# Gated token mixing, feed-forward layers and banded attention with sinks

A Trainium2 kernel in raw Bass, and a series of changes to it. Each change is traced through the code, then its result is given.

The kernel runs gated token mixing, two feed-forward layers and banded attention over 1024 tokens; the attention has four key groups of eight query blocks each. Most matrix operands are split into a rounded upper part, written by the scalar engine, and a remainder, written by the vector engine or gpsimd, so that TensorE can accumulate several products in PSUM. In the attention loop TensorE writes logits to banks 0 and 1, the vector engine adds the bias to them in `lg` and takes their maximum, the scalar engine exponentiates, gpsimd normalises, and TensorE transposes the result and multiplies it by the values. Every engine runs its own program with its own `Count` objects, and semaphores alone order the engines against each other. `Count` turns a block index into the semaphore value to await, both in unrolled code and inside a `Fori` loop.

## The inputs

The reference program's inputs, by name, type and shape:

~~~text
x: float32 [1, 1024, 1024]
a_norm: float32 [1, 1024]
a_w_in: float32 [1, 1024, 2048]
a_v_norm: float32 [1, 1024]
a_w_s: float32 [1, 8, 128, 128]
a_b_s: float32 [1, 8, 128]
a_w_out: float32 [1, 1024, 1024]
f_norm: float32 [2, 1024]
f_w_in: float32 [2, 1024, 5632]
f_conv_w: float32 [2, 3, 5632]
f_conv_b: float32 [2, 5632]
f_w_out: float32 [2, 2816, 1024]
kv_norm: float32 [1024]
w_kv: float32 [1024, 512]
k_norm: float32 [64]
b_norm: float32 [1, 1024]
b_w_q: float32 [1, 1024, 1024]
b_q_norm: float32 [1, 64]
b_sinks: float32 [1, 16]
b_w_o: float32 [1, 1024, 1024]
~~~

## The kernel

This version passes the check below. Parts that the changes do not touch are left out, as marked.

~~~python
from contextlib import ExitStack
import concourse.bass as bass
from concourse import mybir
P = 128
D = 1024
T = 1024
KT = D // P
NCH = T // P
HALF = T // 2
HD = 64
NKV = 4
QPK = 4
FF = 2816
FT = FF // P
PAIRS = FT // 2
HB = 1024
RING = 3
EPS = 1e-6
MASKED = 1e30
ALU = mybir.AluOpType
ACT = mybir.ActivationFunctionType
F32 = mybir.dt.float32
F32R = mybir.dt.float32r
AX_X = mybir.AxisListType.X
COL_A_NORM = 0
COL_F_NORM = COL_A_NORM + KT
COL_KV_NORM = COL_F_NORM + 2 * KT
COL_B_NORM = COL_KV_NORM + KT
COL_A_V = COL_B_NORM + KT
COL_QG = COL_A_V + KT
COL_KG = COL_QG + 1
COL_SINK = COL_KG + 1
COL_CONV = COL_SINK + 16
N_PARAM = COL_CONV + 2 * 4 * 2 * FT
FFN_SLOTS = (0, 2, 1)
R_BANK = (3, 6)
LOADS_BEFORE_KV = 3 * KT // 2 + 2 * FT // 2
ADDED = (0, 14, 30, 44)
OUTS_A = 2 * KT
OUTS_F = OUTS_A + PAIRS * 2 * KT
COLS_ALL = (D + 2 * NKV * HD + D) // 512
TILES_A = KT // 2
BANKS_B = [OUTS_F // 4 + NKV * KT] * 2 + [OUTS_F // 4] * 2
BANKS_ALL = [n + PAIRS * KT // 2 for n in BANKS_B]
def step_outs(n):
    o = (2 * n + 4) % (2 * KT)
    return [(o // KT, o % KT), (o // KT, o % KT + 1)]
class Count:
    def __init__(self, start=0):
        self.start, self.n, self.i, self.stride, self.first = start, 0, None, 0, 0
    def add(self, k=1):
        self.n += k
        return self.now()
    def now(self, off=0):
        v = self.start + self.n + off
        return v if self.i is None else self.i * self.stride + v
    def some(self):
        return self.i is not None or self.start + self.n > 0
    def enter(self, i, stride, first=0):
        self.start, self.n = self.start + self.n - first * stride, 0
        self.i, self.stride, self.first = i, stride, first
    def leave(self, trips):
        assert self.n == self.stride, (self.n, self.stride)
        self.start += self.stride * (trips + self.first)
        self.n, self.i = 0, None
def build(nc, x_t, w_av, w_au, w_ao, w_f_in, w_f_out, w_kv, w_q, w_o, w_s, b_s, params, out_t):
    ctx = ExitStack()
    with ctx:
        def sem(name):
            return ctx.enter_context(nc.semaphore(name))
        def sb(name, shape, dt, where=None):
            return (where or ctx).enter_context(nc.sbuf_tensor(name, shape, dt))
# ... lines 73 to 128 left out
        banks = ctx.enter_context(nc.psum_tensor("banks", [P, 8, HALF], F32))
        def flat(b0, n):
            return banks[:, b0:b0 + n, :].rearrange("p b t -> p (b t)")
        def twice(ap):
            return ap.unsqueeze(2).broadcast_to([P, ap.shape[1], 2, HD])
# ... lines 134 to 212 left out
        def _(sp):
# ... lines 214 to 236 left out
            def pairs(w, n):
                def body(i):
                    load(0, w[i * 2])
                    load(1, w[i * 2 + 1])
                looped(n[0], n[1], body, (1, 1, 0))
            pairs(w_av, (1, 3))
            pairs(w_au, (0, 4))
            pairs(w_ao, (0, 4))
            def ffn(layer):
                gate = layer * 2 * FT
                up = gate + FT
# ... lines 248 to 268 left out
            for half in range(2):
                tok = slice(half * HALF, (half + 1) * HALF)
                for dt in range(KT):
                    o = half * KT + dt
                    sp.wait_ge(out_free[o % 4], BANKS_ALL[o % 4] - 3 + o // 4)
                    sp.dma_start(out_t[dt * P:(dt + 1) * P, tok], xT[:, dt, tok]).then_inc(out_stored, 16)
            sp.wait_ge(out_stored, 16 * 2 * KT)
        @block.gpsimd
        def _(pool):
            nc.gpsimd.memset(ones[:, :], 1.0).then_inc(ones_done, 1)
            nc.gpsimd.memset(ident[:, :], 0.0).then_inc(consts_done, 1)
            pool.wait_ge(consts_done, 1)
            nc.gpsimd.affine_select(out=ident[:, :], in_=ident[:, :], compare_op=ALU.not_equal, fill=1.0,
                                    base=0, pattern=[[-1, P]], channel_multiplier=1).then_inc(consts_done, 1)
            for s in range(2):
                pool.sem_inc(cols_free[s], 1)
            pool.wait_ge(ws_landed, 16)
            w_in = ug[:, 0, :].rearrange("p (g t) -> p g t", g=8)
            nc.gpsimd.affine_select(out=w_in, in_=w_in, compare_op=ALU.is_ge, fill=0.0, base=0,
                                    pattern=[[0, 8], [1, P]], channel_multiplier=-1).then_inc(consts_done, 1)
            hh = Count()
            def h_odd(h_hi, h_lo):
                for half in range(2):
                    tok = slice(half * HALF, (half + 1) * HALF)
                    for k in range(1, KT, 2):
                        pool.wait_ge(h_hi_done, hh.add(2))
                        nc.gpsimd.tensor_tensor(h_lo[:, k, tok], h_f[:, 1, :], h_hi[:, k, tok].bitcast(F32),
                                                ALU.subtract).then_inc(h_ready[1], 1)
            h_odd(h_hi_a, h_lo_a)
            h_odd(h_hi_f, h_lo_f)
            use = [Count(LOADS_BEFORE_KV), Count(LOADS_BEFORE_KV)]
            def gains(col):
                for s in range(2):
                    w = w_raw[:, s, :].rearrange("p (k c) -> p k c", k=4)
                    pool.wait_ge(w_landed[s], use[s].add() * 16)
                    nc.gpsimd.tensor_tensor(w, w, par[:, col + 4 * s:col + 4 * s + 4].unsqueeze(2)
                                            .broadcast_to([P, 4, 256]), ALU.mult).then_inc(w_scaled[s], 1)
# ... lines 306 to 314 left out
            for s in range(2):
                pool.wait_ge(w_landed[s], use[s].add() * 16)
                pool.sem_inc(w_scaled[s], 1)
            pool.wait_ge(cols_free[0], 1 + COLS_ALL)
            pool.wait_ge(cols_free[1], 1 + COLS_ALL)
            nc.gpsimd.iota(dist[:, :, :], pattern=[[-P, 2], [-1, P]], base=P, channel_multiplier=1,
                           allow_small_or_imprecise_dtypes=True).then_inc(consts_done, 1)
            pool.wait_ge(consts_done, 4)
            nc.gpsimd.affine_select(out=dist[:, 0, :], in_=dist[:, 0, :], compare_op=ALU.is_gt, fill=MASKED,
                                    base=0, pattern=[[1, P]], channel_multiplier=-1).then_inc(consts_done, 1)
            nc.gpsimd.affine_select(out=dist[:, 1, :], in_=dist[:, 1, :], compare_op=ALU.is_ge, fill=MASKED,
                                    base=0, pattern=[[-1, P]], channel_multiplier=1).then_inc(consts_done, 1)
            for h in range(NKV * QPK):
                last = nc.gpsimd.memset(slopes[:, h:h + 1], -(2.0 ** (-8.0 * (h + 1) / (NKV * QPK))))
            last.then_inc(consts_done, 1)
            blk = Count()
            def probabilities(n):
                b0 = 1 if n == 0 else 0
                pool.wait_ge(den_done, blk.add())
                p = lg[:, n % 2, :, b0:2, :].rearrange("p h b s -> p h (b s)")
                nc.gpsimd.tensor_tensor(p, p, small[:, 4 + n % 2, 16:20].unsqueeze(2)
                                        .broadcast_to([P, QPK, P * (2 - b0)]), ALU.mult).then_inc(p_done, 1)
            with pool.Fori(0, NKV) as j:
                blk.enter(j, NCH)
                for n in range(NCH):
                    probabilities(n)
                blk.leave(NKV)
            h_odd(h_hi_f, h_lo_f)
        @block.scalar
        def _(act):
            use = [Count() for _ in range(RING)]
            def split(slot, landed=w_landed, by=16):
                act.wait_ge(landed[slot], use[slot].add() * by)
                nc.scalar.activation(w_hi[:, slot, :], w_raw[:, slot, :], ACT.Copy).then_inc(w_hi_done[slot], 1)
            def split_scaled(slot):
                act.wait_ge(w_scaled[slot], use[slot].add() - LOADS_BEFORE_KV)
                nc.scalar.activation(w_hi[:, slot, :], w_raw[:, slot, :], ACT.Copy).then_inc(w_hi_done[slot], 1)
            def square(norm, half, k):
                j = 7 * half + k - 1
# ... lines 354 to 357 left out
            def root(norm, half):
                c = slice(4 * half, 4 * half + 4)
                act.wait_ge(rec_done, 2 * norm + half + 1)
                nc.scalar.activation(small[:, 2, c], small[:, 3, c], ACT.Sqrt).then_inc(root_done, 1)
            def h_upper(norm, half, k, h_hi):
                act.wait_ge(h_f32, 16 * norm + 8 * half + k + 1)
                nc.scalar.activation(h_hi[:, k, half * HALF:(half + 1) * HALF], h_f[:, k % 2, :],
                                     ACT.Copy).then_inc(h_hi_done, 1)
            def norm_halves(norm, h_hi, ready, mid, late):
# ... lines 367 to 381 left out
                for k in range(KT):
                    h_upper(norm, 1, k, h_hi)
            def loop(first, trips, counts, body):
                with act.Fori(first, first + trips) as i:
                    for c, st in counts:
                        c.enter(i, st, first)
                    body(i)
                    for c, st in counts:
                        c.leave(trips)
            def x_ready(half, k):
                if k == 0:
                    act.wait_ge(x_landed[half], 16 * KT)
# ... lines 394 to 399 left out
            def split_pair(s, split):
                act.wait_ge(cols_half, halves.add())
                split(0)
                act.wait_ge(cols_full[s], cols[s].add())
                split(1)
# ... lines 405 to 412 left out
            act.wait_ge(vr_rec, 1)
            nc.scalar.activation(small[:, 2, 0:NCH], small[:, 3, 0:NCH], ACT.Sqrt).then_inc(vr_root, 1)
            tiles = [Count(), Count()]
            g_n = Count()
            def vn_upper(n):
                act.wait_ge(vf_done, n)
                nc.scalar.activation(vn_hi[:, :, :], nrm[:, 0, :].rearrange("p (n c) -> p n c", c=P),
                                     ACT.Copy).then_inc(vn_hi_done, 1)
# ... lines 421 to 426 left out
            def mixed(g):
                act.wait_ge(mix_full, g_n.add())
                nc.scalar.activation(nrm[:, 1, :].rearrange("p (n t) -> p n t", t=P),
                                     flat(4, 4).rearrange("p (n t) -> p n t", t=2 * P)[:, :, P:2 * P],
                                     ACT.Copy, scale=par[:, bass.ds(g + COL_A_V, 1)]).then_inc(mix_gain, 1)
            vn_upper(1)
            gate(0, None)
            def u_step(g, s):
                mixed(g)
                vn_upper(g_n.now(1))
                gate(1 - s, g_n.now())
            def u_body(i):
                u_step(i * 2, 0)
                u_step(i * 2 + 1, 1)
            loop(0, 3, [(use[0], 1), (use[1], 1), (tiles[0], 1), (tiles[1], 1), (g_n, 2)], u_body)
            u_step(6, 0)
            def y_upper(g):
                act.wait_ge(y_done, g + 1)
                nc.scalar.activation(h_hi_a[:, bass.ds(g, 1), :].rearrange("p a (n t) -> p (a n) t", t=P),
                                     v_sb[:, :, bass.ds(g * P, P)], ACT.Copy).then_inc(y_hi_done, 1)
            y_upper(0)
            y_upper(1)
# ... lines 449 to 478 left out
                def gate_tap(s, i):
                    if silus.some():
                        act.wait_ge(prod_done, silus.now(-s))
                    tap(s, g_sb[:, s, :], i * 2 + s)
                def silu(s):
                    act.wait_ge(tile_free[s], tiles[s].now())
                    nc.scalar.activation(g_sb[:, s, :], g_sb[:, s, :], ACT.Silu).then_inc(silu_done, 1)
                    silus.add()
                def up_tap(s, i):
                    tap(s, u_sb[:, s, :], i * 2 + (s + FT))
                def product_upper(s):
                    act.wait_ge(prod_done, hi_n.add())
                    nc.scalar.activation(c_hi_f[:, s, :], u_sb[:, s, :], ACT.Copy).then_inc(c_hi_done, 1)
# ... lines 492 to 527 left out
            def f_ready(half, k):
                act.wait_ge(out_free[k % 4], OUTS_F // 4 - 4 + 2 * half + k // 4 + 1)
            def kv_late():
                act.wait_ge(out_full[3], OUTS_F // 4)
                split_scaled(1)
            norm_halves(2, h_hi_b, f_ready, lambda: split_scaled(0), kv_late)
            heads = Count()
            def head_squares(s):
                if heads.some():
                    act.wait_ge(hms_done, heads.now())
                nc.scalar.activation(nrm[:, 0:2, :].rearrange("p a n -> p (a n)"), flat(4 * s, 4),
                                     ACT.Square).then_inc(hsq_done, 1)
            def head_root():
                act.wait_ge(hms_done, heads.add())
                nc.scalar.activation(small[:, 2, :], small[:, 3, :], ACT.Sqrt).then_inc(hroot, 1)
            split_pair(0, split_scaled)
            head_squares(0)
# ... lines 545 to 548 left out
            def q_body(i):
                for s in range(2):
                    split_pair(s, split_scaled)
                    head_squares(s)
                    head_root()
# ... lines 554 to 559 left out
            act.wait_ge(gain_ready, 1)
            def q_upper(j, n):
                nc.scalar.activation(q2[:, :, 0, :],
                                     q_sb[:, bass.ds(j, 1), n, :].rearrange("p a (h d) -> p (a h) d", d=HD),
                                     ACT.Copy).then_inc(q2_hi_done, 1)
            def q_copy(off):
                act.wait_ge(qT_full, blk.now(off))
                nc.scalar.activation(qT[:, :, :].rearrange("p h t -> p (h t)"), flat(6, 1),
                                     ACT.Copy).then_inc(qT_done, 1)
            def p_upper(m):
                st = slice(1 if m == 0 else 0, 2)
                act.wait_ge(pT_full, blk.now(-1))
                nc.scalar.activation(pT_hi[:, st, :], banks[:, 2 + st.start:4, :],
                                     ACT.Copy).then_inc(pT_hi_done, 1)
            def o_upper(m):
                act.wait_ge(o_full, blk.now(-1))
                o_ps = banks[:, 7, :].rearrange("p (m e t) -> p m e t", m=2, e=2)
                for e in range(2):
                    last = nc.scalar.activation(o_hi[e * HD:(e + 1) * HD, :, m * P:(m + 1) * P],
                                                o_ps[e * HD:(e + 1) * HD, :, e, :], ACT.Copy)
                last.then_inc(o_hi_done, 1)
            def v_upper(j, part):
                t = slice(4 * part, 4 * part + 4)
                nc.scalar.activation(vd_hi[:, t, :, :], twice(vv_sb[:, t, bass.ds(j * HD, HD)]),
                                     ACT.Copy).then_inc(vd_hi_done, 1)
            def core(j, first):
                nc.scalar.activation(kdup[:, :, :, :], twice(k_sb[:, :, bass.ds(j * HD, HD)]),
                                     ACT.Copy).then_inc(kdup_done, 1)
                q_upper(j, 0)
                if not first:
                    p_upper(6)
                act.wait_ge(kT_full, grp.add())
                nc.scalar.activation(kT_hi[:, :], flat(0, 2), ACT.Copy,
                                     scale=small[:, 5, 0:1]).then_inc(kT_hi_done, 1)
                q_copy(1)
                v_upper(j, 0)
                q_upper(j, 1)
                if not first:
                    o_upper(6)
                for n in range(NCH):
                    old = n >= 2 or (n == 1 and not first)
                    if n and old:
                        p_upper((n - 2) % NCH)
                    act.wait_ge(negm_done, blk.now(1))
                    b0 = 1 if n == 0 else 0
                    for h in range(QPK):
                        nc.scalar.activation(lg[:, n % 2, h, b0:2, :], lg[:, n % 2, h, b0:2, :], ACT.Exp,
                                             bias=small[:, 6, h:h + 1], accum_out=small[:, 7, h:h + 1])
                    nc.scalar.activation(small[:, 7, 4:8], small[:, 6, 4:8], ACT.Exp).then_inc(exp_done, 1)
                    if n + 1 < NCH:
                        q_copy(2)
                    if n + 2 < NCH:
                        q_upper(j, n + 2)
                    if n and old:
                        o_upper((n - 2) % NCH)
                    if n == 1:
                        v_upper(j, 1)
                    if not first:
                        if n < 6:
                            o_outs.add()
                        if n == 4:
                            act.wait_ge(out_full[1], o_outs.now(-1))
                            split(0)
                        if n == 6:
                            act.wait_ge(out_full[1], o_outs.now())
                            split(1)
                    if n >= 6:
                        o_outs.add()
                    blk.add()
# ... lines 629 to 636 left out
            def b_ready(half, k):
                act.wait_ge(out_free[k % 2], BANKS_B[0] - KT + 4 * half + k // 2 + 1)
            def f_late():
                act.wait_ge(out_full[1], BANKS_B[1] - 2)
                split(0)
# ... lines 642 to 644 left out
        def _(dve):
            use = [Count() for _ in range(RING)]
            steps = Count()
            def link(ins):
                ins.then_inc(dve_step, 1)
                dve.wait_ge(dve_step, steps.add())
            def split(slot):
                dve.wait_ge(w_hi_done[slot], use[slot].add())
                nc.vector.tensor_tensor(w_lo[:, slot, :], w_raw[:, slot, :], w_hi[:, slot, :].bitcast(F32),
                                        ALU.subtract).then_inc(w_ready[slot], 1)
            def refine(r, root, mean, tmp):
                link(nc.vector.tensor_tensor(tmp, root, root, ALU.mult))
# ... lines 657 to 667 left out
            def mean_square(norm, half):
                c = slice(4 * half, 4 * half + 4)
                dve.wait_ge(ms_full, 2 * norm + half + 1)
                link(nc.vector.tensor_scalar(small[:, 1, c], banks[:, R_BANK[half], 0:4], 1.0 / D, EPS,
                                             ALU.mult, ALU.add))
                nc.vector.reciprocal(small[:, 3, c], small[:, 1, c]).then_inc(rec_done, 1)
            def diagonals(norm, half):
                c = slice(4 * half, 4 * half + 4)
# ... lines 676 to 694 left out
            def h_lower(norm, half, k, h_hi, h_lo):
                tok = slice(half * HALF, (half + 1) * HALF)
                dve.wait_ge(h_hi_done, 16 * norm + 8 * half + k + 1)
                nc.vector.tensor_tensor(h_lo[:, k, tok], h_f[:, 0, :], h_hi[:, k, tok].bitcast(F32),
                                        ALU.subtract).then_inc(h_ready[0], 1)
            def h_tiles(norm, half, h_hi, h_lo, gain):
                for k in range(KT):
                    h_scaled(norm, half, k, gain)
                    if k % 2:
                        h_lower(norm, half, k - 1, h_hi, h_lo)
# ... lines 705 to 730 left out
            def loop(first, trips, counts, body):
                with dve.Fori(first, first + trips) as i:
                    for c, st in counts:
                        c.enter(i, st, first)
                    body(i)
                    for c, st in counts:
                        c.leave(trips)
            outs = [Count() for _ in range(4)]
            def add_out(b, dt, half):
                dve.wait_ge(out_full[b], outs[b].add())
                x = xT[:, bass.ds(dt, 1), half * HALF:(half + 1) * HALF].rearrange("p a t -> p (a t)")
                nc.vector.tensor_tensor(x, banks[:, 4 + b, :], x, ALU.add).then_inc(out_free[b], 1)
            def add_pair_outs(dh):
                for d in range(4):
                    for half in range(2):
                        add_out((2 * d + half) % 4, 4 * dh + d, half)
            def nothing(*_):
                pass
# ... lines 749 to 752 left out
            nc.vector.tensor_tensor(wst[:, :, 1, :], ug[:, 0, :].rearrange("p (g t) -> p g t", g=8),
                                    wst[:, :, 0, :].bitcast(F32), ALU.subtract).then_inc(ws_ready, 1)
            cols = [Count(1), Count(1)]
            v_sq = nrm[:, 0:2, :].rearrange("p a (n c) -> p (a n) c", c=256)
# ... lines 757 to 768 left out
            link(nc.vector.tensor_scalar(small[:, 1, 0:NCH], small[:, 1, 0:NCH], 1.0 / D, EPS, ALU.mult, ALU.add))
            nc.vector.reciprocal(small[:, 3, 0:NCH], small[:, 1, 0:NCH]).then_inc(vr_rec, 1)
            dve.wait_ge(vr_root, 1)
            refine(small[:, 2, 0:NCH], small[:, 2, 0:NCH], small[:, 1, 0:NCH], small[:, 3, 0:NCH])
            g_n = Count()
            dve.wait_ge(bs_landed, 16)
            def normalised(g, n):
# ... lines 776 to 780 left out
                nc.vector.tensor_tensor(vn_lo[:, :, :], vf, vn_hi[:, :, :].bitcast(F32),
                                        ALU.subtract).then_inc(vn_ready, 1)
            def mixed(g, s):
                dve.wait_ge(mix_gain, g_n.add())
# ... lines 785 to 797 left out
            def u_step(g, s):
                mixed(g, s)
                normalised(g + 1, g_n.now(1))
                split(1 - s)
                tiles[1 - s].add()
            def u_body(i):
                u_step(i * 2, 0)
                u_step(i * 2 + 1, 1)
            loop(0, 3, [(use[0], 1), (use[1], 1), (g_n, 2), (steps, 2), (tiles[0], 1), (tiles[1], 1)], u_body)
            u_step(6, 0)
            def y_lower(g):
                dve.wait_ge(y_hi_done, g + 1)
                nc.vector.tensor_tensor(h_lo_a[:, bass.ds(g, 1), :].rearrange("p a (n t) -> p (a n) t", t=P),
                                        v_sb[:, :, bass.ds(g * P, P)],
                                        h_hi_a[:, bass.ds(g, 1), :].rearrange("p a (n t) -> p (a n) t", t=P)
                                        .bitcast(F32), ALU.subtract).then_inc(y_ready, 1)
            y_lower(0)
            y_lower(1)
# ... lines 816 to 840 left out
            def ffn(layer):
# ... lines 842 to 851 left out
                def gate_taps(s, i):
                    taps(s, g_sb[:, s, :], i * 2 + s)
                def product(s, i):
                    taps(s, u_sb[:, s, :], i * 2 + (s + FT))
                    dve.wait_ge(tile_free[s], tap_n[s].now(TILES_A))
                    dve.wait_ge(silu_done, hi_n.add())
                    nc.vector.tensor_tensor(u_sb[:, s, :], u_sb[:, s, :], g_sb[:, s, :],
                                            ALU.mult).then_inc(prod_done, 1)
                def product_lower(s):
                    dve.wait_ge(c_hi_done, lo_n.add())
                    nc.vector.tensor_tensor(c_lo_f[:, s, :], u_sb[:, s, :], c_hi_f[:, s, :].bitcast(F32),
                                            ALU.subtract).then_inc(c_ready, 1)
                if layer:
                    split(s2)
                gate_taps(0, 0)
                split(s0)
                gate_taps(1, 0)
                def body(i):
                    split(s1)
                    product(0, i - 1)
                    split(s2)
                    product_lower(0)
                    product(1, i - 1)
# ... lines 875 to 895 left out
            def head_norm(s, dst):
# ... lines 897 to 901 left out
                link(nc.vector.tensor_scalar(small[:, 1, :], small[:, 1, :], 1.0 / HD, EPS, ALU.mult, ALU.add))
                nc.vector.reciprocal(small[:, 3, :], small[:, 1, :]).then_inc(hms_done, 1)
                dve.wait_ge(hroot, n)
                refine(small[:, 2, :], small[:, 2, :], small[:, 1, :], small[:, 3, :])
# ... lines 906 to 920 left out
            nc.vector.scalar_tensor_tensor(out=small[:, 5, 0:1], in0=par[:, COL_QG:COL_QG + 1],
                                           scalar=float(HD) ** -0.5, in1=par[:, COL_KG:COL_KG + 1],
                                           op0=ALU.mult, op1=ALU.mult).then_inc(gain_ready, 1)
            dve.wait_ge(gain_ready, 1)
            dve.wait_ge(consts_done, 7)
            blk, grp = Count(), Count()
            sinks = small[:, 5, 4:8]
            top, negm, sink_arg = small[:, 4, 0:4], small[:, 6, 0:4], small[:, 6, 4:8]
            sums, sink_exp = small[:, 7, 0:4], small[:, 7, 4:8]
            def q_lower(j, n, off):
                dve.wait_ge(q2_hi_done, blk.now(off))
                nc.vector.tensor_tensor(q2[:, :, 1, :],
                                        q_sb[:, bass.ds(j, 1), n, :].rearrange("p a (h d) -> p (a h) d", d=HD),
                                        q2[:, :, 0, :].bitcast(F32), ALU.subtract).then_inc(q2_ready, 1)
            def p_lower(m):
                st = slice(1 if m == 0 else 0, 2)
                dve.wait_ge(pT_hi_done, blk.now(-1))
                nc.vector.tensor_tensor(pT_lo[:, st, :], banks[:, 2 + st.start:4, :],
                                        pT_hi[:, st, :].bitcast(F32), ALU.subtract).then_inc(pT_ready, 1)
            def o_lower(m):
                dve.wait_ge(o_hi_done, blk.now(-1))
                o_ps = banks[:, 7, :].rearrange("p (m e t) -> p m e t", m=2, e=2)
                for e in range(2):
                    part = slice(e * HD, (e + 1) * HD)
                    last = nc.vector.tensor_tensor(o_lo[part, :, m * P:(m + 1) * P], o_ps[part, :, e, :],
                                                   o_hi[part, :, m * P:(m + 1) * P].bitcast(F32), ALU.subtract)
                last.then_inc(o_ready, 1)
            def v_lower(j, part, n):
                t = slice(4 * part, 4 * part + 4)
                dve.wait_ge(vd_hi_done, n)
                nc.vector.tensor_tensor(vd_lo[:, t, :, :], twice(vv_sb[:, t, bass.ds(j * HD, HD)]),
                                        vd_hi[:, t, :, :].bitcast(F32), ALU.subtract).then_inc(vd_ready, 1)
            def add_step_outs(n):
                for half, dt in step_outs(n):
                    add_out(dt % 2, dt, half)
            vds = Count()
            def core(j, first):
                q_lower(j, 0, 1)
                if not first:
                    p_lower(6)
                nc.vector.tensor_copy(sinks, par[:, bass.ds(j * QPK + COL_SINK, QPK)])
                for h in range(QPK):
                    last = nc.vector.tensor_scalar(bias_j[:, h, :, :], dist[:, :, :],
                                                   slopes[:, bass.ds(j * QPK + h, 1)], None, ALU.mult)
                last.then_inc(bias_done, 1)
                dve.wait_ge(kT_hi_done, grp.add())
                nc.vector.scalar_tensor_tensor(out=kT_lo[:, :], in0=flat(0, 2), scalar=small[:, 5, 0:1],
                                               in1=kT_hi[:, :].bitcast(F32), op0=ALU.mult,
                                               op1=ALU.subtract).then_inc(kT_ready, 1)
                if not first:
                    add_step_outs(0)
                v_lower(j, 0, vds.add())
                if not first:
                    o_lower(6)
                dve.wait_ge(bias_done, grp.now())
                for n in range(NCH):
                    old = n >= 2 or (n == 1 and not first)
                    b0 = 1 if n == 0 else 0
                    dve.wait_ge(lg_full, blk.now(1))
                    if n + 1 < NCH:
                        q_lower(j, n + 1, 2)
                    else:
                        p_lower(n - 2)
                    for h in range(QPK):
                        last = nc.vector.tensor_tensor_reduce(
                            lg[:, n % 2, h, b0:2, :].rearrange("p b s -> p (b s)"),
                            banks[:, h // 2, h % 2 * 256:h % 2 * 256 + P * (2 - b0)],
                            bias_j[:, h, b0:2, :].rearrange("p b s -> p (b s)"),
                            1.0, sinks[:, h:h + 1], ALU.add, ALU.max, top[:, h:h + 1])
                    last.then_inc(lg_done, 1)
                    dve.wait_ge(lg_done, blk.now(1))
                    link(nc.vector.tensor_scalar(negm, top, -1.0, None, ALU.mult))
                    nc.vector.tensor_tensor(sink_arg, negm, sinks, ALU.add).then_inc(negm_done, 1)
                    if n and old and n + 1 < NCH:
                        p_lower((n - 2) % NCH)
                    if (n and not first) or n >= 6:
                        add_step_outs(n)
                    dve.wait_ge(exp_done, blk.now(1))
                    link(nc.vector.tensor_tensor(small[:, 4, 8:12], sums, sink_exp, ALU.add))
                    nc.vector.reciprocal(small[:, 4 + n % 2, 16:20], small[:, 4, 8:12]).then_inc(den_done, 1)
                    if n and old:
                        o_lower((n - 2) % NCH)
                    if n == 1:
                        v_lower(j, 1, vds.add())
                    if not first:
                        if n == 4:
                            split(0)
                        if n == 6:
                            split(1)
                    blk.add()
            core(0, True)
            loop(1, NKV - 1, [(use[0], 1), (use[1], 1), (blk, NCH), (grp, 1), (steps, 2 * NCH), (vds, 2),
                              (outs[0], NCH), (outs[1], NCH)], lambda j: core(j, False))
            p_lower(6)
            add_step_outs(0)
            o_lower(6)
            blk.add()
            p_lower(7)
            add_step_outs(1)
            o_lower(7)
            norm_halves(3, h_hi_f, h_lo_f, COL_F_NORM + KT, nothing,
# ... lines 1022 to 1027 left out
        def _(pe):
            use = [Count() for _ in range(RING)]
            def loop(first, trips, counts, body):
                with pe.Fori(first, first + trips) as i:
                    for c, st in counts:
                        c.enter(i, st, first)
                    body(i)
                    for c, st in counts:
                        c.leave(trips)
# ... lines 1037 to 1042 left out
            def spread(norm, half):
                pe.wait_ge(diag_done, 2 * norm + half + 1)
                nc.tensor.matmul(banks[:, R_BANK[half], :], ones[:, :], acc[:, half, :], start=True,
                                 stop=True).then_inc(r_full, 1)
            def h_wait(norm, half, k):
                pe.wait_ge(h_ready[k % 2], 8 * norm + 4 * half + k // 2 + 1)
            def three(out, w_h, w_l, m_h, m_l, start, stop, **kw):
                nc.tensor.matmul(out, w_h, m_h, start=start, stop=False, **kw)
                nc.tensor.matmul(out, w_h, m_l, start=False, stop=False, **kw)
                return nc.tensor.matmul(out, w_l, m_h, start=False, stop=stop, **kw)
            cols = [Count(1), Count(1)]
            def columns(s, h_hi, h_lo, norm=None, then=None):
                pe.wait_ge(cols_free[s], cols[s].now())
                for half in range(2):
                    for kh in range(2):
                        if half == 0:
                            pe.wait_ge(w_ready[kh], use[kh].add())
                        for n in range(4 * half, 4 * half + 4):
                            bank, c0 = 4 * s + n // 2, n % 2 * 256
# ... lines 1062 to 1069 left out
                        if half:
                            mm.then_inc(cols_full[s] if kh else cols_half, 1)
                        if then and (half, kh) == (0, 0):
                            then()
                cols[s].add()
            tiles = [Count(), Count()]
            def rows(slot, s, h_hi, h_lo):
                pe.wait_ge(w_ready[slot], use[slot].add())
                if tiles[s].some():
                    pe.wait_ge(tile_free[s], tiles[s].now())
# ... lines 1080 to 1087 left out
            def first_rows(norm, slots, h_hi, h_lo, then):
                pe.wait_ge(w_ready[slots[0]], use[slots[0]].add())
                pe.wait_ge(w_ready[slots[1]], use[slots[1]].add())
                for half in range(2):
                    tok = slice(half * HALF, (half + 1) * HALF)
# ... lines 1093 to 1105 left out
            def out_bank(b, pieces):
# ... lines 1107 to 1111 left out
                outs[b].add()
            def pair_out(b, slot, d, half, c_hi, c_lo):
                tok = slice(half * HALF, (half + 1) * HALF)
                out_bank(b, [(w_hi[:, slot, k * 512 + d * P:k * 512 + (d + 1) * P],
                              w_lo[:, slot, k * 512 + d * P:k * 512 + (d + 1) * P],
                              c_hi[:, k, tok], c_lo[:, k, tok]) for k in range(2)])
            def pair_outs(slot, c_hi, c_lo):
                pe.wait_ge(w_ready[slot], use[slot].add())
                for d in range(4):
                    for half in range(2):
                        pair_out((2 * d + half) % 4, slot, d, half, c_hi, c_lo)
# ... lines 1123 to 1126 left out
            def v_body(i):
                columns(0, h_hi_a, h_lo_a, norm=0)
                columns(1, h_hi_a, h_lo_a)
# ... lines 1130 to 1146 left out
            def u_body(i):
                mix(i * 2 + 1)
                rows(0, 0, h_hi_a, h_lo_a)
                mix(i * 2 + 2)
                rows(1, 1, h_hi_a, h_lo_a)
# ... lines 1152 to 1154 left out
            def o_tile(s, y_wait):
                pe.wait_ge(w_ready[s], use[s].add())
                for b in (2 * s, 2 * s + 1):
                    if outs[b].some():
# ... lines 1159 to 1173 left out
            def o_body(i):
                o_tile(0, False)
                o_tile(1, False)
# ... lines 1177 to 1179 left out
            def ffn(norm, then):
# ... lines 1181 to 1193 left out
                pe.wait_ge(c_ready, pairs.add(2))
                pe.wait_ge(w_ready[s1], use[s1].add())
                pe.wait_ge(w_ready[s2], use[s2].add())
            def tail_out(half, dt):
                pair_out(dt % 4, (s1, s2)[dt // 4], dt % 4, half, c_hi_f, c_lo_f)
            def norm_beside(norm, out, at):
# ... lines 1200 to 1216 left out
            def q_body(i):
                columns(0, h_hi_b, h_lo_b)
                columns(1, h_hi_b, h_lo_b)
# ... lines 1220 to 1222 left out
            pe.wait_ge(consts_done, 2)
            blk, grp = Count(), Count()
            def q_transpose(off):
                pe.wait_ge(q2_ready, blk.now(off))
                for h in range(QPK):
                    mm = nc.tensor.transpose(banks[:, 6, h * P:(h + 1) * P],
                                             q2[:, h, :, :].rearrange("p a d -> p (a d)").bitcast(F32),
                                             ident[:, :])
                mm.then_inc(qT_full, 1)
            def logits(n):
                pe.wait_ge(qT_done, blk.now(1))
                if n:
                    pe.wait_ge(lg_done, blk.now())
                k0 = max(n - 1, 0) * P
                for h in range(QPK):
                    to = banks[:, h // 2, h % 2 * 256:(h % 2 + 1) * 256]
                    nc.tensor.matmul(to, qT[:, h, :], kT_hi[:, k0:k0 + 256], start=True, stop=False)
                    mm = nc.tensor.matmul(to, qT[:, h, :], kT_lo[:, k0:k0 + 256], start=False, stop=True)
                mm.then_inc(lg_full, 1)
            def weighted(m, wait_o):
                pe.wait_ge(pT_ready, blk.now(-1))
                if wait_o:
                    pe.wait_ge(o_ready, blk.now(-2))
                if m in (0, 4):
                    pe.wait_ge(vd_ready, grp.now() * 2 - (1 if m == 0 else 0))
                keys = (1,) if m == 0 else (0, 1)
                for b in keys:
                    v = m - 1 + b
                    mm = three(banks[:, 7, :], vd_hi[:, v, :, :].rearrange("p a d -> p (a d)"),
                               vd_lo[:, v, :, :].rearrange("p a d -> p (a d)"),
                               pT_hi[:, b, :], pT_lo[:, b, :], b == keys[0], b == 1)
                mm.then_inc(o_full, 1)
            def p_transpose(m):
                pe.wait_ge(p_done, blk.now())
                for b in ((1,) if m == 0 else (0, 1)):
                    for h in range(QPK):
                        mm = nc.tensor.transpose(banks[:, 2 + b, h * P:(h + 1) * P],
                                                 lg[:, m % 2, h, b, :], ident[:, :])
                mm.then_inc(pT_full, 1)
            def attn_out(half, dt):
                pair_out(dt % 2, dt // 4, dt % 4, half, o_hi, o_lo)
            def step_out(n, which):
                half, dt = step_outs(n)[which]
                if which == 0:
                    if n == 0 or n == 6:
                        slot = 1 if n == 0 else 0
                        pe.wait_ge(w_ready[slot], use[slot].add())
                    if n == 6:
                        pe.wait_ge(o_ready, blk.now(-2))
                    if n == 2:
                        pe.wait_ge(o_ready, blk.now(-2))
                attn_out(half, dt)
            def core(j, first):
                if not first:
                    step_out(0, 0)
                    pe.wait_ge(lg_done, blk.now())
                pe.wait_ge(kdup_done, grp.add())
                for n in range(NCH):
                    mm = nc.tensor.transpose(banks[:, n // 4, n % 4 * P:(n % 4 + 1) * P],
                                             kdup[:, n, :, :].rearrange("p a d -> p (a d)"), ident[:, :])
                mm.then_inc(kT_full, 1)
                q_transpose(1)
                if not first:
                    step_out(0, 1)
                    weighted(6, True)
                    p_transpose(7)
                pe.wait_ge(kT_ready, grp.now())
                for n in range(NCH):
                    logits(n)
                    has_outs = (n and not first) or n >= 6
                    if has_outs:
                        step_out(n, 0)
                    if n + 1 < NCH:
                        q_transpose(2)
                    if has_outs:
                        step_out(n, 1)
                    if n >= 2 or (n == 1 and not first):
                        weighted((n - 2) % NCH, not first or n > 2)
                    if n:
                        p_transpose(n - 1)
                    blk.add()
            core(0, True)
            loop(1, NKV - 1, [(use[0], 1), (use[1], 1), (blk, NCH), (grp, 1), (outs[0], NCH), (outs[1], NCH)],
                 lambda j: core(j, False))
            step_out(0, 0)
            weighted(6, True)
# ... lines 1309 to 1321 left out
def kernel(**inputs):
# ... lines 1323 to 1326 left out
    def by_features(w):
        return w.reshape(KT, P, -1, P).transpose(2, 1, 0, 3).reshape(-1, P, HB)
    def by_columns(w):
        return w.reshape(2, 4, P, -1, 256).transpose(3, 0, 2, 1, 4).reshape(-1, P, HB)
    def by_inputs(w):
        return w.reshape(-1, 2, P, 2, 512).transpose(0, 3, 2, 1, 4).reshape(-1, P, HB)
    def per_tile(g):
        return g.reshape(-1, P).T
    conv = [per_tile(c) for layer in range(2) for c in (*a["f_conv_w"][layer], a["f_conv_b"][layer])]
    params = np.concatenate(
        [per_tile(a["a_norm"]), per_tile(a["f_norm"]), per_tile(a["kv_norm"]), per_tile(a["b_norm"]),
         per_tile(a["a_v_norm"]), np.tile(a["b_q_norm"].reshape(HD, 1), (2, 1)),
         np.tile(a["k_norm"].reshape(HD, 1), (2, 1)), np.tile(a["b_sinks"].reshape(1, -1), (P, 1)), *conv], 1)
# ... lines 1340 to 1356 left out
    for name, array in arrays.items():
        feeds[f"in_{name}"] = np.ascontiguousarray(array)
        args.append(nc.dram_tensor(f"in_{name}", array.shape, F32, kind="ExternalInput").ap())
    args.append(nc.dram_tensor("out_t", (D, T), F32, kind="ExternalOutput").ap())
# ... lines 1361 to 1364 left out
~~~

## The check

Each version is built for the chip and then run in the instruction-level simulator with its race detector on. The run must end, and the outputs must be finite and agree with the reference within bounds. A version can fail by a data race (a PSUM bank conflict among them), a semaphore race, a deadlock, NaN or inf, wrong values, a read of memory that it has not written, or a refusal by the build. The simulator fills memory that was never written with NaN and refuses most reads of bytes that still belong to an earlier tile.

## Change 1, to the kernel above

~~~diff
--- before.py
+++ after.py
@@ -598,19 +598,19 @@
                     o_upper(6)
                 for n in range(NCH):
                     old = n >= 2 or (n == 1 and not first)
-                    if n and old:
+                    if old:
                         p_upper((n - 2) % NCH)
+                    if n + 1 < NCH:
+                        q_copy(2)
+                    if n + 2 < NCH:
+                        q_upper(j, n + 2)
                     act.wait_ge(negm_done, blk.now(1))
                     b0 = 1 if n == 0 else 0
                     for h in range(QPK):
                         nc.scalar.activation(lg[:, n % 2, h, b0:2, :], lg[:, n % 2, h, b0:2, :], ACT.Exp,
                                              bias=small[:, 6, h:h + 1], accum_out=small[:, 7, h:h + 1])
                     nc.scalar.activation(small[:, 7, 4:8], small[:, 6, 4:8], ACT.Exp).then_inc(exp_done, 1)
-                    if n + 1 < NCH:
-                        q_copy(2)
-                    if n + 2 < NCH:
-                        q_upper(j, n + 2)
-                    if n and old:
+                    if old:
                         o_upper((n - 2) % NCH)
                     if n == 1:
                         v_upper(j, 1)
@@ -950,8 +950,9 @@
                 dve.wait_ge(vd_hi_done, n)
                 nc.vector.tensor_tensor(vd_lo[:, t, :, :], twice(vv_sb[:, t, bass.ds(j * HD, HD)]),
                                         vd_hi[:, t, :, :].bitcast(F32), ALU.subtract).then_inc(vd_ready, 1)
-            def add_step_outs(n):
-                for half, dt in step_outs(n):
+            def add_step_outs(n, which=(0, 1)):
+                for w in which:
+                    half, dt = step_outs(n)[w]
                     add_out(dt % 2, dt, half)
             vds = Count()
             def core(j, first):
@@ -968,19 +969,19 @@
                                                in1=kT_hi[:, :].bitcast(F32), op0=ALU.mult,
                                                op1=ALU.subtract).then_inc(kT_ready, 1)
                 if not first:
-                    add_step_outs(0)
+                    add_step_outs(0, (0,))
                 v_lower(j, 0, vds.add())
                 if not first:
                     o_lower(6)
                 dve.wait_ge(bias_done, grp.now())
+                q_lower(j, 1, 2)
                 for n in range(NCH):
                     old = n >= 2 or (n == 1 and not first)
                     b0 = 1 if n == 0 else 0
                     dve.wait_ge(lg_full, blk.now(1))
-                    if n + 1 < NCH:
-                        q_lower(j, n + 1, 2)
-                    else:
-                        p_lower(n - 2)
+                    if n >= 2 or not first:
+                        dve.wait_ge(pT_full, blk.now(-1))
+                    nc.vector.memset(small[:, 4, 28:29], 0.0)
                     for h in range(QPK):
                         last = nc.vector.tensor_tensor_reduce(
                             lg[:, n % 2, h, b0:2, :].rearrange("p b s -> p (b s)"),
@@ -991,14 +992,16 @@
                     dve.wait_ge(lg_done, blk.now(1))
                     link(nc.vector.tensor_scalar(negm, top, -1.0, None, ALU.mult))
                     nc.vector.tensor_tensor(sink_arg, negm, sinks, ALU.add).then_inc(negm_done, 1)
-                    if n and old and n + 1 < NCH:
+                    if old:
                         p_lower((n - 2) % NCH)
-                    if (n and not first) or n >= 6:
-                        add_step_outs(n)
+                    if n + 2 < NCH:
+                        q_lower(j, n + 2, 3)
+                    if not first or n >= 6:
+                        add_step_outs(n, (0, 1) if n else (1,))
                     dve.wait_ge(exp_done, blk.now(1))
                     link(nc.vector.tensor_tensor(small[:, 4, 8:12], sums, sink_exp, ALU.add))
                     nc.vector.reciprocal(small[:, 4 + n % 2, 16:20], small[:, 4, 8:12]).then_inc(den_done, 1)
-                    if n and old:
+                    if old:
                         o_lower((n - 2) % NCH)
                     if n == 1:
                         v_lower(j, 1, vds.add())
@@ -1229,10 +1232,10 @@
                                              q2[:, h, :, :].rearrange("p a d -> p (a d)").bitcast(F32),
                                              ident[:, :])
                 mm.then_inc(qT_full, 1)
-            def logits(n):
-                pe.wait_ge(qT_done, blk.now(1))
+            def logits(n, off):
+                pe.wait_ge(qT_done, blk.now(off))
                 if n:
-                    pe.wait_ge(lg_done, blk.now())
+                    pe.wait_ge(lg_done, blk.now(off - 1))
                 k0 = max(n - 1, 0) * P
                 for h in range(QPK):
                     to = banks[:, h // 2, h % 2 * 256:(h % 2 + 1) * 256]
@@ -1283,19 +1286,19 @@
                 mm.then_inc(kT_full, 1)
                 q_transpose(1)
                 if not first:
-                    step_out(0, 1)
                     weighted(6, True)
                     p_transpose(7)
                 pe.wait_ge(kT_ready, grp.now())
+                logits(0, 1)
                 for n in range(NCH):
-                    logits(n)
-                    has_outs = (n and not first) or n >= 6
-                    if has_outs:
-                        step_out(n, 0)
                     if n + 1 < NCH:
                         q_transpose(2)
-                    if has_outs:
+                    if (n and not first) or n >= 6:
+                        step_out(n, 0)
+                    if not first or n >= 6:
                         step_out(n, 1)
+                    if n + 1 < NCH:
+                        logits(n + 1, 2)
                     if n >= 2 or (n == 1 and not first):
                         weighted((n - 2) % NCH, not first or n > 2)
                     if n:
~~~

The change issues the logits of blocks 1 to 7 of a group one block earlier, moves q_copy, q_upper and q_lower ahead to match, and splits add_step_outs. Two things are to be checked: whether the pT_full wait at blk.now(-1) keeps the reduction into lg[:, n % 2] behind the transposes that read that slot, and whether the lg_done wait at off - 1 keeps logits(n + 1) behind the reads of banks 0 and 1.

`p_transpose(m)` reads `lg[:, m % 2, h, b, :]` and raises `pT_full` on its last transpose. Let B = 8j + n. The reduction of block n rewrites slot n % 2, last read by the transposes of block B - 2. TensorE now issues `logits(n + 1, 2)` ahead of `p_transpose(n - 1)`, so `lg_full` says nothing about those transposes. The added wait asks for `blk.now(-1)` = B - 1 increments, which are blocks 0 to B - 2. The Trainium skill's TensorE page says that matmuls complete in program order, so the last one covers the rest. In the first group, blocks 0 and 1 skip the wait and follow no earlier block in their slots.

`logits(n + 1, 2)` awaits `lg_done` at `blk.now(1)` = B + 1. One increment per block sits on the fourth reduction, so blocks 0 to B have finished reading banks 0 and 1. `logits(0, 1)` skips this wait, but `pe.wait_ge(lg_done, blk.now())` precedes the key transposes of later groups, and `kT_ready` follows both reads of `flat(0, 2)`. The `qT_done` target of `logits(n + 1, 2)`, B + 2, is what `q_copy(2)` supplies.

Verdict: it passes the check.

Result: the version passed the check.

## Change 2, to the kernel above

~~~diff
--- before.py
+++ after.py
@@ -973,14 +973,14 @@
                 if not first:
                     o_lower(6)
                 dve.wait_ge(bias_done, grp.now())
+                q_lower(j, 1, 2)
                 for n in range(NCH):
                     old = n >= 2 or (n == 1 and not first)
                     b0 = 1 if n == 0 else 0
                     dve.wait_ge(lg_full, blk.now(1))
-                    if n + 1 < NCH:
-                        q_lower(j, n + 1, 2)
-                    else:
-                        p_lower(n - 2)
+                    if n >= 2 or not first:
+                        dve.wait_ge(pT_full, blk.now(-1))
+                    nc.vector.memset(small[:, 4, 28:29], 0.0)
                     for h in range(QPK):
                         last = nc.vector.tensor_tensor_reduce(
                             lg[:, n % 2, h, b0:2, :].rearrange("p b s -> p (b s)"),
~~~

On the vector engine, the change replaces the loop's q_lower(j, n + 1, 2) and its else-branch p_lower(n - 2) with one q_lower(j, 1, 2) before the loop, a pT_full wait and a memset. Two things are to be checked: whether q2_ready reaches the count that q_transpose awaits for every block, and whether pT_ready reaches the count that weighted awaits for every block.

In `core(0, True)` the vector block now calls `q_lower(j, 0, 1)` and `q_lower(j, 1, 2)` and no other, so `q2_ready` reaches 2. TensorE's `q_transpose(1)` and block 0's `q_transpose(2)` ask for 1 and 2. Block 1's asks for `blk.now(2)` = 3, after `logits(1)` has already been issued.

TensorE stops there with `qT_full` at 2. The scalar engine finishes block 1's exponentials, then `q_copy(2)` awaits `qT_full` at 3 and holds back `v_upper(j, 1)`, so `vd_hi_done` stays at 1. The vector engine finishes block 1's reciprocal, then `v_lower(j, 1, vds.add())` awaits `vd_hi_done` at 2. Its next `q_lower` lies in the following group, behind that wait. Vector waits on scalar, scalar on TensorE, and TensorE on vector: the circle is closed.

`pT_ready` has a second fault. The remaining call, guarded by `n + 1 < NCH`, runs at n = 2 to 6 of the first group and gives 5, while `weighted(5)` at n = 7 awaits 6. TensorE stops in block 1 and meets the first fault six blocks earlier.

Verdict: it deadlocks.

Result: the version deadlocked.

~~~text
DeadlockException: Deadlock detected!
simulate(): machine quiescent with 35 timeline(s) still parked — deadlock:
  core 0 I-1218: parked on SemWait { wait: SyncWait { sync_type: semaphore, id: 180, ant_name: Some("qT_full"), wait_mode: sem_ge_imm, wait_value: Some(3), wait_reg: None }, receive_overhead_ns: 8 }
  core 0 I-1219: parked on DeviceAcquire { device: Engine { engine: Activation, component: WAIT_STAGE }, role: OTHER, parts: DeviceParts { mask: 65535, mode: 0 } }
  core 0 I-1220: parked on DeviceAcquire { device: Engine { engine: Activation, component: WAIT_STAGE }, role: OTHER, parts: DeviceParts { mask: 65535, mode: 0 } }
  core 0 I-1222: parked on DeviceAcquire { device: Engine { engine: Activation, component: WAIT_STAGE }, role: OTHER, parts: DeviceParts { mask: 65535, mode: 0 } }
[cut]
~~~

## Change 3, on top of change 1

~~~diff
--- before.py
+++ after.py
@@ -598,12 +598,8 @@
                     o_upper(6)
                 for n in range(NCH):
                     old = n >= 2 or (n == 1 and not first)
-                    if old:
+                    if n and old:
                         p_upper((n - 2) % NCH)
-                    if n + 1 < NCH:
-                        q_copy(2)
-                    if n + 2 < NCH:
-                        q_upper(j, n + 2)
                     act.wait_ge(negm_done, blk.now(1))
                     b0 = 1 if n == 0 else 0
                     for h in range(QPK):
~~~

The change removes q_copy(2) and q_upper(j, n + 2) from ahead of the exponentials in the scalar block's loop, and writes the p_upper guard as n and old. Two things are to be checked: whether qT_done still reaches the count that logits(n + 1, 2) awaits, and whether q2_hi_done still reaches the count that q_lower(j, n + 2, 3) awaits.

`qT_done` is raised only by `q_copy`. With the loop's call gone, `core` keeps `q_copy(1)` alone, so the first group brings `qT_done` to 1. `logits(0, 1)` asks for 1 and runs. In block 0 TensorE issues `q_transpose(2)`, then `logits(1, 2)` awaits `blk.now(2)` = 2 and stays there. `lg_full` remains at 1.

`q2_hi_done` is raised only by `q_upper`. Two calls remain, `q_upper(j, 0)` and `q_upper(j, 1)`, which give 2. They serve the vector engine's `q_lower(j, 0, 1)` and `q_lower(j, 1, 2)`. In block 0 the vector engine reduces the logits, raises `negm_done` to 1, and then `q_lower(j, 2, 3)` awaits 3.

The scalar engine passes block 0 on `negm_done` = 1, enters block 1 and awaits 2. That increment belongs to the vector engine's block 1, behind its wait for `q2_hi_done`; the next `q_upper` lies in the following group, behind scalar's wait for `negm_done`. Scalar and vector each hold what the other awaits. The guard `n and old` changes nothing, since `old` is false at n = 0.

Verdict: it deadlocks.

Result: the version deadlocked.

~~~text
DeadlockException: Deadlock detected!
simulate(): machine quiescent with 30 timeline(s) still parked — deadlock:
  core 0 I-1209: parked on DeviceAcquire { device: Engine { engine: Activation, component: WAIT_STAGE }, role: OTHER, parts: DeviceParts { mask: 65535, mode: 0 } }
  core 0 I-1209: parked on SemWait { wait: SyncWait { sync_type: semaphore, id: 184, ant_name: Some("negm_done"), wait_mode: sem_ge_imm, wait_value: Some(2), wait_reg: None }, receive_overhead_ns: 8 }
  core 0 I-1210: parked on DeviceAcquire { device: Engine { engine: Activation, component: WAIT_STAGE }, role: OTHER, parts: DeviceParts { mask: 65535, mode: 0 } }
  core 0 I-1211: parked on DeviceAcquire { device: Engine { engine: Activation, component: WAIT_STAGE }, role: OTHER, parts: DeviceParts { mask: 65535, mode: 0 } }
[cut]
~~~
